# A change to a kernel

A Trainium2 kernel in raw Bass. Each change is traced through the code before it is run; then its result is given, and at the end why.

## The inputs

From the reference program:

~~~python
D_MODEL = 2048
BATCH = 1
SEQ = 256
DEPTH = 1
CHUNK = 64
HEAD_DIM = 64
D_MIX = D_MODEL
A_WIDTH = D_MIX // 4
B_WIDTH = D_MIX // 4
C_WIDTH = D_MIX // 4
D_WIDTH = D_MIX - A_WIDTH - B_WIDTH - C_WIDTH
A_HEADS = A_WIDTH // HEAD_DIM
B_HEADS = B_WIDTH // HEAD_DIM
C_HEADS = C_WIDTH // (2 * HEAD_DIM)
A_DECAY_LORA = 64
A_ICLR_LORA = 64
A_GATE_LORA = 128
B_LEFT_CHUNKS = 8
B_BAND = (B_LEFT_CHUNKS + 1) * CHUNK
REL_CLIP = 128
T5_BUCKETS = 32
T5_MAX_DIST = 128
Q_BLOCK = 128
CONV_WIDTH = 3
N_GROUPS = 4
EXPERTS_PER_GROUP = 8
N_EXPERTS = N_GROUPS * EXPERTS_PER_GROUP
TOP_K_IN_GROUP = 2
EXPERT_HIDDEN = 256
RMS_EPS = 1e-6
RWKV_GN_EPS = 64e-5
SUBLN_EPS = 1e-5
NEG_INF = -1e30
A_COLS = 3 * A_WIDTH + A_DECAY_LORA + A_ICLR_LORA + A_GATE_LORA
B_COLS = 3 * B_WIDTH
C_COLS = 3 * C_WIDTH
D_COLS = 3 * D_WIDTH
IN_COLS = A_COLS + B_COLS + C_COLS + D_COLS
kernel_name = "hybrid_parallel_heads_streaming_encoder"
~~~

The reference program's inputs, by name, type and shape:

~~~text
x: float32 [1, 256, 2048]
w_in: float32 [1, 2048, 6400]
w_out: float32 [1, 2048, 2048]
norm_mix: float32 [1, 2048]
norm_ffn: float32 [1, 2048]
norm_final: float32 [2048]
rwkv_mu: float32 [1, 1792]
rwkv_w0: float32 [1, 512]
rwkv_w2: float32 [1, 64, 512]
rwkv_a0: float32 [1, 512]
rwkv_a2: float32 [1, 64, 512]
rwkv_g2: float32 [1, 128, 512]
rwkv_k_k: float32 [1, 512]
rwkv_k_a: float32 [1, 512]
rwkv_r_k: float32 [1, 8, 64]
rwkv_gn_w: float32 [1, 512]
rwkv_gn_b: float32 [1, 512]
band_rel_bias: float32 [1, 8, 257]
t5_rel_bias: float32 [32, 4]
diff_lambda_q1: float32 [1, 64]
diff_lambda_k1: float32 [1, 64]
diff_lambda_q2: float32 [1, 64]
diff_lambda_k2: float32 [1, 64]
diff_subln_w: float32 [1, 128]
conv_w: float32 [1, 3, 512]
router_group_w: float32 [1, 2048, 4]
router_group_b: float32 [1, 4]
router_expert_w: float32 [1, 2048, 32]
router_expert_b: float32 [1, 32]
expert_w_gate: float32 [1, 32, 2048, 256]
expert_w_up: float32 [1, 32, 2048, 256]
expert_w_down: float32 [1, 32, 256, 2048]
~~~

## The kernel

This version passes the check below. Parts that the changes do not touch are left out, as marked.

~~~python
from contextlib import ExitStack
import math
import numpy as np
import concourse.bass as bass
from concourse import mybir
P = 128
SEQ, DM = 256, 2048
NM = SEQ // P
KT = DM // P
CH = 64
HD = 64
AW = DM // 4
AT = AW // P
A_COLS = 3 * AW + 64 + 64 + 128
IN_COLS = A_COLS + 9 * AW
U = 256
UA, UX = A_COLS // U, 3 * AW // U
NU_IN = IN_COLS // U
NU_OUT = DM // U
NGR, NEX, EH = 4, 8, 256
NS = 4
NW = 6
CAP = 64
NPAIR = NEX // 2
ROUNDS = SEQ // CAP
REL = 128
T5B = 32
SPAN = SEQ + P
NEG = -1e30
LAM_INIT = 0.8 - 0.6 * math.exp(-0.3 * 0)
DECAY_C = math.exp(-0.5)
def t5_onehot():
    starts = [(-255, 15), (-90, 14), (-63, 13), (-45, 12), (-31, 11), (-22, 10), (-15, 9), (-11, 8),
              (-7, 7), (-6, 6), (-5, 5), (-4, 4), (-3, 3), (-2, 2), (-1, 1), (0, 0), (1, 17), (2, 18),
              (3, 19), (4, 20), (5, 21), (6, 22), (7, 23), (8, 24), (12, 25), (16, 26), (23, 27),
              (32, 28), (46, 29), (64, 30), (91, 31)]
    t = np.zeros((T5B, SPAN), np.float32)
    for n, (r, b) in enumerate(starts):
        end = starts[n + 1][0] if n + 1 < len(starts) else SPAN - 255
        t[b, r + 255:min(end, SPAN - 255) + 255] = 1.0
    return t
def constants():
# ... lines 43 to 54 left out
    before = i < j
    slot = np.broadcast_to(np.arange(P), (P, P))
    down = np.broadcast_to(np.arange(NEX, 0, -1), (P, NEX))
    parts = [ident, ident[::-1], gram.reshape(P, -1), levels[:, 0], levels_t.reshape(P, -1), headones,
             before, slot, down]
    return np.concatenate([np.asarray(a, np.float32) for a in parts], 1)
def build(nc, A, out):
    f32, i32 = mybir.dt.float32, mybir.dt.int32
    ALU, ACT, AX = mybir.AluOpType, mybir.ActivationFunctionType, mybir.AxisListType.X
    ctx = ExitStack()
    with ctx:
        def sb(name, shape, dt=f32):
            return ctx.enter_context(nc.sbuf_tensor(name, shape, dt))
        def sem(name):
            return ctx.enter_context(nc.semaphore(name))
        ring = sb("ring", [P, NS, KT * U])
        KB = 256
        arena = sb("arena", [P, 123 * KB + 64])
        arena_base = nc.sbuf_base - (123 * KB + 64) * 4
        def at_r(name, kb, *shape):
            return nc.alloc_sbuf_tensor_at(name, [P] + list(shape), mybir.dt.float32r,
                                           offset=arena_base + int(kb * 1024))
        def at(kb, *shape):
            n = int(np.prod(shape))
            v = arena[:, int(kb * KB):int(kb * KB) + n]
            names = " ".join(f"d{i}" for i in range(len(shape)))
            if len(shape) == 1:
                return v
            return v.rearrange(f"p ({names}) -> p {names}", **{f"d{i}": s for i, s in enumerate(shape) if i})
# ... lines 84 to 95 left out
        AR = at(73, AT, 2, SEQ)
        nat = at(81, 3, NM, AW)
        NK = at(32, 16, 2, 2, P)
        X, XT = at(64, 16, P), at(93, 16, P)
        CT = at(101, 4, P)
        T1 = at(103, 2, 4, P)
        Gs, Us = at(103, 8, HD), at(105, 8, HD)
        S = [at(101, AT, 2 * HD), at(70, AT, 2 * HD)]
# ... lines 104 to 110 left out
        EX = at(78, 2, 2, 3 * P)
        PT = at(84, 2, 3, P)
# ... lines 113 to 128 left out
        NCONST = 14 * P + NEX
        const = sb("const", [P, NCONST])
        o = 0
        def cut(n):
            nonlocal o
            o += n
            return const[:, o - n:o]
# ... lines 136 to 140 left out
        headones, before, slot_ix = cut(P), cut(P), cut(P)
# ... lines 142 to 179 left out
        bank = [ctx.enter_context(nc.psum_tensor(f"bank{i}", [P, 512], f32)) for i in range(8)]
        K, PJ = bank[:6], bank[6:]
        rel_dram = nc.dram_tensor("rel_scratch", [8, 512], f32)
        t5_dram = nc.dram_tensor("t5_scratch", [4, SPAN], f32)
# ... lines 184 to 190 left out
        names = """logit_dif exp_done goh_done h_half oB_ev oC_ev lam_exp masked owo_used ohi_done olo_done
# ... lines 192 to 196 left out
            rt_ps rank_ps route_done dconv low_used high_used sel_done ga_ps
            ga_ev coef_ps coef_ev th_done h_done hT_ps hT_ev yg_act yg_dve selT_ps selT_ev sct_ps sct_ev go""".split()
        s = {n: sem(n) for n in names}
        class Steps:
            def __init__(self, eng, own):
                self.eng, self.own, self.count = eng, own, {}
            def __call__(self, ins, signal=None):
                g = signal if signal is not None else self.own
                self.count[g] = self.count.get(g, 0) + 1
                ins.then_inc(g, 1)
                self.eng.wait_ge(g, self.count[g])
# ... lines 208 to 212 left out
        NFRONT = NU_IN + NU_OUT
        NU_GROUP = 3 * NEX
        assert NU_GROUP % NW == 0
        NUQ = 12
        NSP = len(osplit)
        NAUX = 8
        def unit_bytes(k):
            return 32 if k % NUQ < 8 else 16
        def landed(k):
            return sum(unit_bytes(n) for n in range(k % NW, k + 1, NW))
        LAND = [landed(NU_GROUP - NW + i) for i in range(NW)]
        def slot(n):
            return n % NS
        def unit_ap(n):
            return ring[:, slot(n), :]
# ... lines 228 to 234 left out
        def bc(v, n=P):
            return bass.AP(v.tensor, v.offset, [[0, n]] + [list(a) for a in v.ap])
        def cols(v):
            return v.rearrange("l (t p) -> p (l t)", p=P)
        NCH, ITEMS = 4, 12
        def maps(i):
            return 2 if i < NCH else 1
        def mx_count(i):
            return 3 * sum(maps(n) for n in range(i + 1))
        @block.sync
        def _(sp):
            for m in range(NM):
                sp.dma_start(xs[:, m, :], x_v[m]).then_inc(x_ld[m], 16)
            for n in range(NFRONT):
                if n >= NS:
                    if n - NS < NU_IN:
                        sp.wait_ge(s["units_used"], n - NS + 1)
                    else:
                        sp.wait_ge(s["olo_done"], 2 * (n - NS + 1 - NU_IN))
                dst = unit_ap(n).rearrange("p (t c) -> p t c", t=KT)
                if n < NU_IN:
                    src = w_in_v[:, :, order[n] * U:(order[n] + 1) * U]
                else:
                    src = w_out_v[:, :, (n - NU_IN) * U:(n - NU_IN + 1) * U]
                sp.dma_start(dst, src).then_inc(ring_ld[slot(n)], 16)
# ... lines 260 to 263 left out
            def group(i, g):
                for k in range(NU_GROUP):
# ... lines 266 to 275 left out
                    if u < 8:
# ... lines 277 to 279 left out
                        sp.dma_start(d[:, 1], wu_v[g][h][u // 4][:, :, cols_]).then_inc(ld, 16)
                    else:
                        sp.dma_start(dst.rearrange("p (a n) -> p a n", a=2),
                                     wd_v[g][h][(u - 8) // 2][u % 2]).then_inc(ld, 16)
# ... lines 284 to 295 left out
        NPAR = 18
        @block.gpsimd
        def _(pool):
# ... lines 299 to 310 left out
            def rsqrt(t):
                pool.wait_ge(s["var_ready"], step.count.get(s["rstd_done"], 0) + 1)
                half = mhalf[:, 0:1]
                if len(t.shape) == 3:
                    half = half.unsqueeze(2)
                step(nc.gpsimd.tensor_tensor(t, t, half.to_broadcast(list(t.shape)), ALU.pow), s["rstd_done"])
# ... lines 317 to 353 left out
            for l in range(1, 6):
                for q in range(4):
                    n = (l - 1) * 4 + q
                    if n == 0:
                        pool.wait_ge(s["gram_ev"], 16)
                    else:
                        pool.wait_ge(s["t1_ps"], n)
                    src = NK[:, 4 * q:4 * q + 4, 0, 0, :]
# ... lines 362 to 386 left out
        def _(act):
            step = Steps(act, act_)
            A_ = nc.scalar.activation
            def copy(dst, src, signal=None, **kw):
                step(A_(dst, src, ACT.Copy, **kw), signal)
# ... lines 392 to 396 left out
            def evac(n, dst, **kw):
                act.wait_ge(s["units_used"], n + 1)
                copy(dst, PJ[n % 2][:, :].rearrange("p (a b) -> p a b", a=2), s["pj_evac"], **kw)
# ... lines 400 to 436 left out
            for i in range(20):
# ... lines 438 to 441 left out
                if i % 4 == 3:
                    u = i // 4
                    evac(nB + u, B_dst[u], scale=HD ** -0.5 if u < 2 else 1.0)
            evac(nB + 5, B_dst[5])
            for c in range(4):
                pb = CH * (c % 2)
                act.wait_ge(s["g_ps"], c + 1)
                copy(Gs[pb:pb + CH], K[0][pb:pb + CH, :].rearrange("p (h v) -> p h v", h=8), s["gs_ev"])
                evac(nC + c, C_dst[c], scale=HD ** -0.5 if c < 2 else 1.0)
            for i in (4, 5):
                evac(nC + i, C_dst[i])
            for m in range(NM):
                act.wait_ge(s["yt_ps"], m + 1)
                copy(yT[:, 0:4, m * P:(m + 1) * P], K[4 + m][:, :].rearrange("p (c n) -> p c n", c=4), s["yt_ev"])
            def exps(i):
                for j in range(maps(i)):
                    for m in range(NM):
                        act.wait_ge(s["mx_done"], mx_count(i))
                        lo, hi = P * m, P * m + P * (m + 1)
                        if i >= 2:
                            act.wait_ge(s["pt_ps"], i - 1)
                        step(A_(EX[:, i % 2, j, lo:hi], K[2 * (i % 2) + j][:, lo:hi], ACT.Exp,
                                bias=nmx[:, i % 2, j, m:m + 1], accum_out=rsum[:, i % 2, j, m:m + 1]), s["ex_done"])
            def pt_copy(i):
                act.wait_ge(s["pt_ps"], i + 1)
                if i >= 2:
                    act.wait_ge(s["o_ps"], i - 1)
                copy(PT[:, i % 2], K[4][:, 0:3 * P].rearrange("p (a b) -> p a b", a=3), s["pt_ev"])
            def out_squares(i):
                act.wait_ge(s["o_ps"], i + 1)
                if i >= 1:
                    act.wait_ge(s["yc_done"], i)
                for m in range(NM):
                    step(A_(th_junk[:, 0:P], PJ[i % 2][:, m * P:(m + 1) * P], ACT.Square,
                            accum_out=cst[:, m, 0:1]), s["osq_done"])
            def out_copy(i):
                act.wait_ge(s["oT_ps"], i + 1)
                copy(yT[:, 8 + i, :], K[5][:, 0:SEQ], s["oC_ev"])
            th_junk = at(72, P)
            exps(0)
            for i in range(ITEMS):
                if i + 1 < ITEMS:
                    exps(i + 1)
                pt_copy(i)
                if 0 <= i - 1 < NCH:
                    out_squares(i - 1)
                if 0 <= i - 2 < NCH:
                    out_copy(i - 2)
            act.wait_ge(s["oB_ev"], 8)
            for t in range(0, 4 * AT, 4):
                step(A_(yTr[:, 0, t:t + 4, :], yT[:, t:t + 4, :], ACT.Copy), s["yhi_done"])
            for i in range(2 * NU_OUT):
                n = NU_IN + i // 2
                act.wait_ge(ring_ld[slot(n)], 16 * (n // NS + 1))
                if i >= NSP:
                    act.wait_ge(s["owo_used"], i - NSP + 1)
                step(A_(osplit[i % NSP][:, 0, :], unit_ap(n)[:, (i % 2) * (KT * U // 2):(i % 2 + 1) * (KT * U // 2)],
                        ACT.Copy), s["ohi_done"])
            for b in range(8):
                act.wait_ge(s["xt2_ps"], b + 1)
                copy(xT[:, 2 * b:2 * b + 2, :], bank[b][:, :].rearrange("p (t n) -> p t n", t=2), s["xt2_ev"])
            act.wait_ge(s["logit_dif"], 1)
            step(A_(e_dif[:, :, 0:NGR], e_dif[:, :, 0:NGR], ACT.Exp), s["exp_done"])
            act.wait_ge(s["logit_dif"], 2)
            step(A_(e_dif[:, :, NGR:], e_dif[:, :, NGR:], ACT.Exp), s["exp_done"])
            act.wait_ge(s["route_done"], 1)
            def selT_copy(q, par):
                act.wait_ge(s["selT_ps"], q + 1)
                A_(SelT[:, par], bank[1][:, 0:2 * P].rearrange("p (m n) -> p m n", m=2),
                   ACT.Copy).then_inc(s["selT_ev"], 1)
            def xg_copy(q, par, b, bk):
                act.wait_ge(s["ga_ps"], q * 4 + (b + 1))
                A_(xg[:, par, 4 * b:4 * b + 4, :], bk[:, :].rearrange("p (t n) -> p t n", t=4),
                   ACT.Copy).then_inc(s["ga_ev"], 1)
            def group(i):
                for h in range(2):
                    q = i * 2 + h
                    def tanh(st_):
                        for n in ("low_used", "high_used"):
                            act.wait_ge(s[n], i * NU_GROUP + (NW + NUQ * h + 4 * st_ + 4))
                        A_(th[:, st_, :], bank[2 + st_][:, 0:EH], ACT.Tanh, scale=0.5).then_inc(s["th_done"], 1)
                    def hT_copy(st_):
                        act.wait_ge(s["hT_ps"], q * 2 + (st_ + 1))
                        A_(hT[:, st_], bank[0][:, 0:2 * P].rearrange("p (a b) -> p a b", a=2),
                           ACT.Copy).then_inc(s["hT_ev"], 1)
                    tanh(0)
                    hT_copy(0)
                    selT_copy(q + 1, (h + 1) % 2)
                    tanh(1)
                    xg_copy(q + 1, (h + 1) % 2, 0, bank[1])
                    xg_copy(q + 1, (h + 1) % 2, 1, bank[0])
                    xg_copy(q + 1, (h + 1) % 2, 2, bank[1])
                    hT_copy(1)
                    xg_copy(q + 1, (h + 1) % 2, 3, bank[1])
                    for n in ("low_used", "high_used"):
                        act.wait_ge(s[n], i * NU_GROUP + (NW + NUQ * (h + 1)))
                    for n in range(2):
                        A_(yg[:, n * 512:(n + 1) * 512], bank[4 + n][:, :], ACT.Copy).then_inc(s["yg_act"], 1)
            act.sem_inc(s["hT_ev"], 1)
            selT_copy(0, 0)
            for b in range(4):
                xg_copy(0, 0, b, bank[(b + 1) % 2])
            with act.Fori(0, NGR) as j:
                group(j)
            more = act.value_load(ovi[0:1, 0:1], min_val=0, max_val=1)
            with act.If(more):
                with act.Fori(1, ROUNDS) as r:
                    with act.Fori(0, NGR) as j:
                        group(r * NGR + j)
        @block.tensor
        def _(pe):
            MM = nc.tensor.matmul
            def T(dst, src):
                return nc.tensor.transpose(dst, src, ident)
            pe.wait_ge(const_ld, 16)
            for b in range(8):
                for m in range(NM):
                    if b == 0:
                        pe.wait_ge(s["xs_done"], m + 1)
                    for t in (2 * b, 2 * b + 1):
                        ins = T(bank[b][:, (t % 2) * SEQ + m * P:(t % 2) * SEQ + (m + 1) * P], xs[:, m, t::KT])
                ins.then_inc(s["xt_ready"], 1)
            pe.wait_ge(s["xt_done"], 8)
            def project(n, natural=False):
                pe.wait_ge(ring_ld[slot(n)], 16 * (n // NS + 1))
                if n >= 2:
                    pe.wait_ge(s["pj_evac"], n - 1)
                w = unit_ap(n).rearrange("p (t c) -> p t c", t=KT)
                for h in range(2):
                    for t in range(KT):
                        a, b = (xT[:, t, h * P:(h + 1) * P], w[:, t, :]) if natural else \
                            (w[:, t, h * P:(h + 1) * P], xT[:, t, :])
                        ins = MM(PJ[n % 2][:, h * U:(h + 1) * U], a, b, start=t == 0, stop=t == KT - 1)
                ins.then_inc(s["units_used"], 1)
            for n in range(UA + 2):
                project(n)
                if n == 2:
                    pe.wait_ge(par_ld, 16 * NPAR)
                    MM(K[0][0:4, 0:SPAN], t5t[:, :], t5h, start=True, stop=True).then_inc(s["t5_ps"], 1)
            pe.wait_ge(s["t5_ev"], 1)
            pe.wait_ge(s["tanhA"], 2)
            for c in range(AT):
                MM(K[c // 2][:, (c % 2) * SEQ:(c % 2 + 1) * SEQ], lora[0:64, c * P:(c + 1) * P], mA[0:64, 12, :],
                   start=True, stop=True)
                MM(K[2 + c // 2][:, (c % 2) * SEQ:(c % 2 + 1) * SEQ], lora[64:128, c * P:(c + 1) * P],
                   mA[64:128, 12, :], start=True, stop=True)
            pe.wait_ge(s["sgA"], 1)
            for m in range(NM):
                ins = MM(K[4 + m][:, :], mA[:, 13, m * P:(m + 1) * P], g2[:, :], start=True, stop=True)
            ins.then_inc(s["lora_ps"], 1)
            project(UA + 2)
            pe.wait_ge(s["kr_done"], 1)
            pe.wait_ge(s["lora_ev"], 8)
            for c in range(AT):
                ins = MM(K[c // 2][:, (c % 2) * SEQ:(c % 2 + 1) * SEQ], headones, kmod[:, c, :], start=True, stop=True)
            ins.then_inc(s["kkn_ps"], 1)
            for n in range(UA + 3, UA + 6):
                project(n)
            pe.wait_ge(s["prep_done"], 1)
            pe.wait_ge(s["g_ev"], 2)
            for m in range(NM):
                for c in range(AT):
                    ins = MM(K[5][:, m * 8 + 2 * c:m * 8 + 2 * c + 2], mA[:, 4 + c, m * P:(m + 1) * P],
                             headones[:, 0::HD], start=True, stop=True)
            ins.then_inc(s["bon_ps"], 1)
            pe.wait_ge(s["bon_ev"], 1)
            for i, src in enumerate((bh, kh, mA[:, 8:12, :])):
                for m in range(NM):
                    for c in range(AT):
                        ins = T(K[2 * i + m][:, c * P:(c + 1) * P], src[:, c, m * P:(m + 1) * P])
                    ins.then_inc(s["nat_ps"], 1)
            for pr in range(16):
# ... lines 614 to 616 left out
                if pr < 4:
                    pe.wait_ge(s["nat_ev"], pr + 1)
                else:
                    pe.wait_ge(s["gram_ev"], pr - 3)
                MM(K[pr % 4][:, 0:2 * P], bh[rows, c, tok], AR[rows, c, :, tok], start=True, stop=True)
# ... lines 622 to 633 left out
            def t1(i):
                q = i % 4
                pe.wait_ge(s["ct_done"], i + 1)
                pe.wait_ge(s["n_ev"], 4)
                if i >= 4:
                    pe.wait_ge(s["xu_ev"], 2 * (i - 3))
                if i >= 2:
                    pe.wait_ge(s["t1_ev"], i - 1)
                for k in range(4):
                    ins = MM(K[i % 2][:, k * P:(k + 1) * P], CT[:, k, :], X[:, 4 * q + k, :], start=True, stop=True)
                ins.then_inc(s["t1_ps"], 1)
            def xu(i):
                q = i % 4
                pe.wait_ge(s["t1_ev"], i + 1)
                if i >= 1:
                    pe.wait_ge(s["xu_ev"], 2 * i)
                for k in range(4):
                    MM(K[2][:, k * P:(k + 1) * P], XT[:, 4 * q + k, :], T1[:, i % 2, k, :], start=True, stop=True)
                for k in range(4):
                    ins = MM(K[3][:, k * P:(k + 1) * P], T1[:, i % 2, k, :], XT[:, 4 * q + k, :], start=True, stop=True)
                ins.then_inc(s["xu_ps"], 1)
# ... lines 655 to 668 left out
                def keys_of(h):
                    return slice(HD * (h % 2), HD * (h % 2) + HD)
# ... lines 671 to 712 left out
            def operands(i, j):
                if i >= NCH:
                    h = i - NCH
                    rows, c = slice(HD * (h % 2), HD * (h % 2) + HD), h // 2
                    return qB[rows, c, :], kB[rows, c, :], biasB[:, h, :]
                rows = slice(HD * j, HD * j + HD)
                return qC[rows, i, :], kC[rows, i, :], biasC[:, i, :]
            def scores(i):
                for j in range(maps(i)):
                    q_, k_, bias_ = operands(i, j)
                    b_ = K[2 * (i % 2) + j]
                    if i >= 2:
                        pe.wait_ge(s["ex_done"], mx_count(i - 2) // 3 * 2)
                    MM(b_[:, 0:P], flip, bias_[:, 0:P], start=True, stop=False)
                    MM(b_[:, 0:P], q_[:, 0:P], k_[:, 0:P], start=False, stop=True)
                    MM(b_[:, P:3 * P], flip, bias_[:, P:3 * P], start=True, stop=False)
                    ins = MM(b_[:, P:3 * P], q_[:, P:2 * P], k_, start=False, stop=True)
                ins.then_inc(s["sc_ps"], 1)
            def transpose_probs(i):
                pe.wait_ge(s["pn_done"], i + 1)
                if i >= 1:
                    pe.wait_ge(s["pt_ev"], i)
                for k in range(3):
                    ins = T(K[4][:, k * P:(k + 1) * P], EX[:, i % 2, 0, k * P:(k + 1) * P])
                ins.then_inc(s["pt_ps"], 1)
            def values(i):
# ... lines 739 to 744 left out
                if i < NCH:
# ... lines 746 to 748 left out
                    MM(bk[:, P:2 * P], pt[:, 2, :], v_[:, 1, :], start=False, stop=True).then_inc(s["o_ps"], 1)
                else:
                    h = i - NCH
                    o_, v_ = bk[HD * (h % 2):HD * (h % 2) + HD, :], vB[:, :, h * HD:(h + 1) * HD]
# ... lines 753 to 755 left out
            def transpose_out(i):
                pe.wait_ge(s["yc_done"], i + 1)
                if i >= 1:
                    pe.wait_ge(s["oC_ev"], i)
                for m in range(NM):
                    ins = T(K[5][:, m * P:(m + 1) * P], yc[:, m, :])
                ins.then_inc(s["oT_ps"], 1)
# ... lines 763 to 789 left out
                            MM(o_, yTr[:, 0, tt, tok], w[:, 0, t, :], start=tt == 0, stop=False)
                            MM(o_, yTr[:, 0, tt, tok], w[:, 1, t, :], start=False, stop=False)
                            ins = MM(o_, yTr[:, 1, tt, tok], w[:, 0, t, :], start=False, stop=tt == KT - 1)
                    ins.then_inc(s["owo_used"], 1)
            pe.wait_ge(s["wo_ev"], NU_OUT)
            for b in range(8):
                for m in range(NM):
                    if b == 0:
                        pe.wait_ge(s["xn2_done"], m + 1)
                    for t in (2 * b, 2 * b + 1):
                        ins = T(bank[b][:, (t % 2) * SEQ + m * P:(t % 2) * SEQ + (m + 1) * P], xn2[:, m, t::KT])
                ins.then_inc(s["xt2_ps"], 1)
            pe.wait_ge(s["xt2_ev"], 8)
            pe.wait_ge(par2_ld, 16 * 4)
            for m in range(NM):
                for t in range(KT):
                    ins = MM(bank[0][:, m * 36:(m + 1) * 36], xT[:, t, m * P:(m + 1) * P], rw[:, t, :],
                             start=t == 0, stop=t == KT - 1)
            ins.then_inc(s["rt_ps"], 1)
            pe.wait_ge(s["goh_done"], 1)
            R = bank[1]
            MM(R[:, 0:NP16], before, pm[:, 0, :], start=True, stop=True)
            MM(R[:, NP16:2 * NP16], ones[:, :], pm[:, 0, :], start=True, stop=False)
            MM(R[:, NP16:2 * NP16], before, pm[:, 1, :], start=False, stop=True)
            MM(R[:, 2 * NP16:3 * NP16], ones[:, :], pm[:, 0, :], start=True, stop=False)
            MM(R[:, 2 * NP16:3 * NP16], ones[:, :], pm[:, 1, :], start=False, stop=True).then_inc(s["rank_ps"], 1)
            def sel_transpose(q):
                pe.wait_ge(s["sel_done"], q + 1)
                for m in range(NM):
                    ins = T(bank[1][:, m * P:(m + 1) * P], Sel[:, m, :])
                ins.then_inc(s["selT_ps"], 1)
            def coefs(hq):
                for a in range(2):
                    for m in range(NM):
                        ins = MM(bank[0][CAP * a:CAP * a + CAP, 0:2], Sel[:, m, CAP * a:CAP * a + CAP],
                                 cw8[:, m, 4 * hq + 2 * a:4 * hq + 2 * a + 2], start=m == 0, stop=m == NM - 1)
                    ins.then_inc(s["coef_ps"], 1)
            def gather(b, bk):
                for k in range(4):
                    t = 4 * b + k
                    for m in range(NM):
                        ins = MM(bk[:, k * P:(k + 1) * P], xn2[:, m, t::KT], Sel[:, m, :], start=m == 0,
                                 stop=m == NM - 1)
                ins.then_inc(s["ga_ps"], 1)
            def scatter(par, n, m, bk):
                MM(bk[:, :], SelT[:, par, m, :], yg[:, n * 512:(n + 1) * 512], start=True,
                   stop=True).then_inc(s["sct_ps"], 1)
            def group(i):
                for h in range(2):
                    q = i * 2 + h
                    nxt, prv = (h + 1) % 2, (h + 1) % 2
                    def gate_up(st_, c):
                        k = NUQ * h + 4 * st_ + c
                        pe.wait_ge(moe_ld[k % NW], i * LAND[k % NW] + landed(k))
                        w = wslot[k % NW].rearrange("p (k a t n) -> p k a t n", k=2, a=2, t=4)
                        for t in range(4):
                            for a, used in enumerate(("low_used", "high_used")):
                                ins = MM(bank[2 + st_][CAP * a:CAP * a + CAP, :], xg[:, h, 4 * c + t, CAP * a:CAP * a + CAP],
                                         w[:, :, a, t, :], start=c == 0 and t == 0, stop=c == 3 and t == 3)
                                if t == 3:
                                    ins.then_inc(s[used], 1)
                    def hidden(st_):
                        pe.wait_ge(s["h_done"], q * 2 + (st_ + 1))
                        for k in range(2):
                            ins = T(bank[0][:, k * P:(k + 1) * P], hb[:, st_, k * P:(k + 1) * P])
                        ins.then_inc(s["hT_ps"], 1)
                    def down(st_, k):
                        kk = NUQ * h + 8 + 2 * st_ + k
                        pe.wait_ge(moe_ld[kk % NW], i * LAND[kk % NW] + landed(kk))
                        w = wslot[kk % NW].rearrange("p (a n) -> p a n", a=2)
                        for n in range(4):
                            for a, used in enumerate(("low_used", "high_used")):
                                ins = MM(bank[4 + n][CAP * a:CAP * a + CAP, :], hT[:, st_, k, CAP * a:CAP * a + CAP],
                                         w[:, a, n * 512:(n + 1) * 512], start=st_ == 0 and k == 0,
                                         stop=st_ == 1 and k == 1)
                                if n == 3:
                                    ins.then_inc(s[used], 1)
                    gate_up(0, 0)
                    gate_up(0, 1)
                    pe.wait_ge(s["yg_act"], q * 2 + 1)
                    pe.wait_ge(s["selT_ev"], q + 1)
                    pe.wait_ge(s["hT_ev"], q * 2 + 1)
                    pe.wait_ge(s["ga_ev"], q * 4 + 4)
                    scatter(prv, 0, 0, bank[0])
                    scatter(prv, 0, 1, bank[1])
                    gate_up(0, 2)
                    pe.wait_ge(s["yg_act"], q * 2 + 2)
                    pe.wait_ge(s["sct_ev"], q * 8 + 1)
                    scatter(prv, 1, 0, bank[0])
                    pe.wait_ge(s["sct_ev"], q * 8 + 2)
                    scatter(prv, 1, 1, bank[1])
                    gate_up(0, 3)
                    pe.wait_ge(s["yg_dve"], q * 2 + 1)
                    pe.wait_ge(s["sct_ev"], q * 8 + 3)
                    scatter(prv, 2, 0, bank[0])
                    pe.wait_ge(s["sct_ev"], q * 8 + 4)
                    scatter(prv, 2, 1, bank[1])
                    gate_up(1, 0)
                    pe.wait_ge(s["sct_ev"], q * 8 + 5)
                    hidden(0)
                    gate_up(1, 1)
                    pe.wait_ge(s["yg_dve"], q * 2 + 2)
                    pe.wait_ge(s["sct_ev"], q * 8 + 6)
                    scatter(prv, 3, 0, bank[1])
                    pe.wait_ge(s["hT_ev"], q * 2 + 2)
                    scatter(prv, 3, 1, bank[0])
                    gate_up(1, 2)
                    pe.wait_ge(s["sct_ev"], q * 8 + 7)
                    sel_transpose(q + 1)
                    pe.wait_ge(s["sct_ev"], q * 8 + 8)
                    coefs(nxt)
                    gate_up(1, 3)
                    pe.wait_ge(s["selT_ev"], q + 3)
                    gather(0, bank[1])
                    down(0, 0)
                    pe.wait_ge(s["coef_ev"], q + 2)
                    gather(1, bank[0])
                    pe.wait_ge(s["ga_ev"], q * 4 + 5)
                    gather(2, bank[1])
                    down(0, 1)
                    pe.wait_ge(s["ga_ev"], q * 4 + 6)
                    hidden(1)
                    pe.wait_ge(s["ga_ev"], q * 4 + 7)
                    gather(3, bank[1])
                    pe.wait_ge(s["hT_ev"], q * 2 + 3)
                    down(1, 0)
                    down(1, 1)
            pe.sem_inc(s["low_used"], NW)
            pe.sem_inc(s["high_used"], NW)
            sel_transpose(0)
            coefs(0)
            pe.wait_ge(s["selT_ev"], 2)
            gather(0, bank[1])
            pe.wait_ge(s["coef_ev"], 1)
            gather(1, bank[0])
            for b in (2, 3):
                pe.wait_ge(s["ga_ev"], b - 1)
                gather(b, bank[(b + 1) % 2])
            with pe.Fori(0, NGR) as j:
                group(j)
            more = pe.value_load(ovi[0:1, 0:1], min_val=0, max_val=1)
            with pe.If(more):
                with pe.Fori(1, ROUNDS) as r:
                    with pe.Fori(0, NGR) as j:
                        group(r * NGR + j)
            q = more * (2 * NGR * (ROUNDS - 1)) + 2 * NGR
            pe.wait_ge(s["yg_act"], q * 2 + 2)
            pe.wait_ge(s["yg_dve"], q * 2 + 2)
            for i in range(8):
                if i >= 2:
                    pe.wait_ge(s["sct_ev"], q * 8 + (i - 1))
                scatter(1, i // 2, i % 2, bank[i % 2])
        @block.vector
        def _(v):
            step = Steps(v, dve)
            V = nc.vector
            TT, TS, STT = V.tensor_tensor, V.tensor_scalar, V.scalar_tensor_tensor
            def norm(src, dst, gain, junk, m, signal=None):
                step(V.tensor_tensor_reduce(junk, src, src, 1.0, 0.0, ALU.mult, ALU.add, st[:, m:m + 1]))
                step(TS(st[:, m:m + 1], st[:, m:m + 1], 1.0 / DM, 1e-6, ALU.mult, ALU.add), s["var_ready"])
                v.wait_ge(s["rstd_done"], step.count[s["var_ready"]])
                step(STT(dst, src, st[:, m:m + 1], gain, ALU.mult, ALU.mult), signal)
            for m in range(NM):
                v.wait_ge(x_ld[m], 16)
                if m == 0:
                    v.wait_ge(gain_ld, 16)
                norm(xs[:, m, :], xs[:, m, :], gain1, junk1, m, s["xs_done"])
            v.wait_ge(par_ld, 16 * NPAR)
            step(TS(omu[:, :], mu[:, :], -1.0, 1.0, ALU.mult, ALU.add), s["prep"])
            step(TS(w0h[:, :], w0h[:, :], 0.5, None, ALU.mult), s["prep"])
            step(TS(a0h[:, :], a0h[:, :], 0.5, None, ALU.mult), s["prep"])
            step(TS(ok_a[:, :], k_a[:, :], -1.0, 1.0, ALU.mult, ALU.add), s["prep"])
            for i in range(2):
                step(V.tensor_tensor_reduce(lamv[:, 2 * i, :], lamv[:, 2 * i, :], lamv[:, 2 * i + 1, :], 1.0, 0.0,
                                            ALU.mult, ALU.add, lam[:, i:i + 1]), s["prep"])
            step(TS(subw[:, :], subw[:, :], 1.0 - LAM_INIT, None, ALU.mult), s["prep"])
            step(V.tensor_copy(relx[:, 0:P], relt[:, 2 * REL:2 * REL + 1].to_broadcast([8, P])), s["relx_done"])
            step(V.tensor_copy(relx[:, P - 1:P - 1 + 2 * REL + 1], relt[:, ::-1]), s["relx_done"])
            step(V.tensor_copy(relx[:, 3 * P:4 * P], relt[:, 0:1].to_broadcast([8, P])), s["relx_done"])
            v.wait_ge(s["pool_pad"], 2)
            for i in range(14):
                v.wait_ge(s["pj_evac"], i // 2 + 1)
                step(TS(mA[:, i, :], pA[:, i, 1:W1], omu[:, i:i + 1], None, ALU.mult))
                step(STT(mA[:, i, :], pA[:, i, 0:SEQ], mu[:, i:i + 1], mA[:, i, :], ALU.mult, ALU.add), s["mixA"])
            r_, k_, v_ = mA[:, 0:4, :], mA[:, 4:8, :], mA[:, 8:12, :]
            v.wait_ge(s["tanhA"], 2)
            step(TS(mA[:, 13, :], mA[:, 13, :], 0.5, 0.5, ALU.mult, ALU.add), s["sgA"])
            for c in range(AT):
                step(TS(kk[:, c, :], k_[:, c, :], k_k[:, c:c + 1], None, ALU.mult))
            step(TT(kmod, kk, kk, ALU.mult), s["kr_done"])
            v.wait_ge(s["lora_ev"], 8)
            step(TS(decay, decay, -0.5 * DECAY_C, -0.5 * DECAY_C, ALU.mult, ALU.add), s["decay_done"])
            step(TS(iclr, iclr, 0.5, 0.5, ALU.mult, ALU.add))
            v.wait_ge(s["knorm_done"], 2)
            step(TS(kmod, kmod, 1e-12, None, ALU.max))
            step(V.reciprocal(kmod, kmod))
            step(TT(kk, kk, kmod, ALU.mult))
            for c in range(AT):
                step(TS(kmod[:, c, :], iclr[:, c, :], k_a[:, c:c + 1], ok_a[:, c:c + 1], ALU.mult, ALU.add))
            step(TT(kmod, kmod, k_, ALU.mult))
            for c in range(AT):
                step(STT(k_[:, c, :], r_[:, c, :], r_k[:, c:c + 1], kmod[:, c, :], ALU.mult, ALU.mult))
# ... lines 992 to 1035 left out
            for c in range(4):
# ... lines 1037 to 1039 left out
                if c < 3:
                    v.wait_ge(s["s_ps"], c + 1)
                    for e in range(2):
# ... lines 1043 to 1045 left out
                        if c == 0:
                            step(V.tensor_copy(new, ps))
                        else:
                            step(TT(new, ps, old, ALU.add))
                        step(TT(new, new, pend[part, :, c:c + 1].to_broadcast([HD, AT, HD]), ALU.mult), s["s_ev"])
# ... lines 1051 to 1080 left out
            def scores(i):
                v.wait_ge(s["sc_ps"], i + 1)
                for j in range(maps(i)):
                    if i >= 2:
                        v.wait_ge(s["ex_done"], mx_count(i - 2) // 3 * 2)
                    for m in range(NM):
                        lo, hi = P * m, P * m + P * (m + 1)
                        step(V.tensor_reduce(mx[:, i % 2, j, m:m + 1], K[2 * (i % 2) + j][:, lo:hi], AX, ALU.max),
                             s["mx_done"])
                    step(TS(nmx[:, i % 2, j, :], mx[:, i % 2, j, :], -1.0, None, ALU.mult), s["mx_done"])
            def normalise(i):
# ... lines 1092 to 1096 left out
                for m in range(NM):
                    lo, hi = P * m, P * m + P * (m + 1)
                    E0, E1 = EX[:, b, 0, lo:hi], EX[:, b, 1, lo:hi]
                    step(TS(E0, E0, rinv[:, b, 0, m:m + 1], None, ALU.mult),
                         s["pn_done"] if n == 1 and m == 1 else None)
                    if n == 2:
                        step(STT(E0, E1, rinv[:, b, 1, m:m + 1], E0, ALU.mult, ALU.add),
                             s["pn_done"] if m == 1 else None)
            def output(i):
                if i >= NCH:
# ... lines 1107 to 1116 left out
                for m in range(NM):
                    step(STT(yc[:, m, :], PJ[i % 2][:, m * P:(m + 1) * P], cst[:, m, 1:2], subw[:, :], ALU.mult,
                             ALU.mult), s["yc_done"] if m == 1 else None)
            scores(0)
            for i in range(ITEMS + 1):
# ... lines 1122 to 1132 left out
            def add_out(u):
                v.wait_ge(s["owo_used"], 2 * u + 2)
                for m in range(NM):
                    t = x2[:, m, u * U:(u + 1) * U]
                    step(TT(t, t, K[2 * (u % 2) + m][:, 0:U], ALU.add), s["wo_ev"] if m == 1 else None)
            for i in range(2 * NU_OUT):
                n = NU_IN + i // 2
# ... lines 1140 to 1153 left out
            def b4(t, n):
                return t.to_broadcast([P, NM, n])
            def r(i):
                return rt[:, :, i:i + 1]
            def first_max(dst, val, best, n):
                step(TT(eq[:, :, 0:n], val, b4(best, n), ALU.is_equal))
                step(TT(eq[:, :, 0:n], eq[:, :, 0:n], down8[:, NEX - n:NEX].unsqueeze(1).to_broadcast([P, NM, n]),
                        ALU.mult))
                step(V.tensor_reduce(r(15), eq[:, :, 0:n], AX, ALU.max))
                step(TT(dst, eq[:, :, 0:n], b4(r(15), n), ALU.is_equal))
            lgg = lg[:, :, 0:NGR]
            step(V.tensor_reduce(r(0), lgg, AX, ALU.max))
            step(TT(e_dif[:, :, 0:NGR], lgg, b4(r(0), NGR), ALU.subtract), s["logit_dif"])
            first_max(goh[:, :, :], lgg, r(0), NGR)
            e_all = lg[:, :, NGR:36].rearrange("p m (g e) -> p m g e", g=NGR)
            for m in range(NM):
                step(TT(e32[:, m], e_all[:, m], goh[:, m, :].unsqueeze(2).to_broadcast([P, NGR, NEX]), ALU.mult))
                step(V.tensor_reduce(esel[:, m, :], e32[:, m].rearrange("p g e -> p e g"), AX, ALU.add))
            step(V.tensor_reduce(r(1), esel[:, :, :], AX, ALU.max))
            step(TT(e_dif[:, :, NGR:], esel[:, :, :], b4(r(1), NEX), ALU.subtract), s["logit_dif"])
            v.wait_ge(s["exp_done"], 2)
            step(V.tensor_reduce(r(2), e_dif[:, :, 0:NGR], AX, ALU.add))
            step(V.reciprocal(r(3), r(2)))
            epv = e_dif[:, :, NGR:]
            step(V.tensor_reduce(r(4), epv, AX, ALU.max))
            first_max(oh[:, :, :], epv, r(4), NEX)
            step(STT(ep[:, :, :], oh[:, :, :], -2.0, epv, ALU.mult, ALU.add))
            step(V.tensor_reduce(r(5), ep[:, :, :], AX, ALU.max))
            step(TT(r(6), r(4), r(5), ALU.add))
            step(V.reciprocal(r(7), r(6)))
            step(TT(r(7), r(7), r(3), ALU.mult))
            step(TT(r(8), r(4), r(7), ALU.mult))
            step(TT(r(9), r(5), r(7), ALU.mult))
            step(TT(cw8[:, :, :], oh[:, :, :], b4(r(8), NEX), ALU.mult))
            first_max(oh2[:, :, :], ep[:, :, :], r(5), NEX)
            step(TT(oh[:, :, :], oh[:, :, :], oh2[:, :, :], ALU.add))
            step(V.tensor_reduce(in_pair[:, :, :], oh[:, :, :].rearrange("p m (q e) -> p m q e", e=2), AX, ALU.max))
            for m in range(NM):
                step(TT(pm[:, m, :].rearrange("p (g q) -> p g q", g=NGR),
                        goh[:, m, :].unsqueeze(2).to_broadcast([P, NGR, NPAIR]),
                        in_pair[:, m, :].unsqueeze(1).to_broadcast([P, NGR, NPAIR]), ALU.mult),
                     s["goh_done"] if m == NM - 1 else None)
            step(TT(oh2[:, :, :], oh2[:, :, :], b4(r(9), NEX), ALU.mult))
            step(TT(cw8[:, :, :], cw8[:, :, :], oh2[:, :, :], ALU.add))
            for n in range(4):
                step(V.memset(yg[:, n * 512:(n + 1) * 512], 0.0), s["yg_act"] if n < 2 else s["yg_dve"])
            step(V.memset(SelT[:, 1], 0.0), s["selT_ev"])
            step(V.memset(keys[:, :, ROUNDS * NP16:], -1.0))
            v.wait_ge(s["rank_ps"], 1)
            step(TS(gk[:, :, :], bank[1][:, 0:2 * NP16].rearrange("p (m g) -> p m g", m=2), 1.0, None, ALU.add))
            step(TT(gk[:, :, :], gk[:, :, :], pm[:, :, :], ALU.mult))
            for n in range(ROUNDS):
                step(TS(keys[:, :, n * NP16:(n + 1) * NP16], gk[:, :, :], -1.0 - CAP * n, None, ALU.add))
            step(TS(ovf[:, 0:NP16], bank[1][:, 2 * NP16:3 * NP16], float(CAP), None, ALU.is_gt))
            step(V.tensor_reduce(ovf[:, NP16:NP16 + 1], ovf[:, 0:NP16], AX, ALU.max))
            step(V.tensor_copy(ovi[:, :], ovf[:, NP16:NP16 + 1]), s["route_done"])
            def select(col):
                TT(Sel[:, :, :].rearrange("p m (a c) -> p m a c", a=2),
                   slot_ix[:, 0:CAP].unsqueeze(1).unsqueeze(1).to_broadcast([P, NM, 2, CAP]),
                   keys[:, :, bass.ds(col, 2)].unsqueeze(3).to_broadcast([P, NM, 2, CAP]),
                   ALU.is_equal).then_inc(s["sel_done"], 1)
            def coef_copy(q, par):
                v.wait_ge(s["coef_ps"], q * 2 + 2)
                TS(coef[:, par, :], bank[0][:, 0:2], 0.5, None, ALU.mult).then_inc(s["coef_ev"], 1)
            def add_scattered(q, n, m, bk):
                v.wait_ge(s["sct_ps"], q * 8 + (2 * n + m + 1))
                t = x2[:, m, n * 512:(n + 1) * 512]
                TT(t, t, bk[:, :], ALU.add).then_inc(s["sct_ev"], 1)
            def group(i):
                for h in range(2):
                    q = i * 2 + h
                    def gating(st_):
                        v.wait_ge(s["th_done"], q * 2 + (st_ + 1))
                        b = bank[2 + st_]
                        STT(hb[:, st_, :], th[:, st_, :], 1.0, b[:, 0:EH], ALU.add, ALU.mult).then_inc(s["h_half"], 1)
                        v.wait_ge(s["h_half"], q * 2 + (st_ + 1))
                        STT(hb[:, st_, :], hb[:, st_, :], coef[:, h, st_:st_ + 1], b[:, EH:2 * EH], ALU.mult,
                            ALU.mult).then_inc(s["h_done"], 1)
                    v.wait_ge(s["ga_ps"], q * 4 + 4)
                    select(q * 2 + 2)
                    add_scattered(q, 0, 0, bank[0])
                    add_scattered(q, 0, 1, bank[1])
                    add_scattered(q, 1, 0, bank[0])
                    add_scattered(q, 1, 1, bank[1])
                    v.wait_ge(s["coef_ev"], q + 1)
                    gating(0)
                    add_scattered(q, 2, 0, bank[0])
                    add_scattered(q, 2, 1, bank[1])
                    add_scattered(q, 3, 0, bank[1])
                    add_scattered(q, 3, 1, bank[0])
                    coef_copy(q + 1, (h + 1) % 2)
                    gating(1)
                    for n in ("low_used", "high_used"):
                        v.wait_ge(s[n], i * NU_GROUP + (NW + NUQ * (h + 1)))
                    for n in range(2, 4):
                        V.tensor_copy(yg[:, n * 512:(n + 1) * 512], bank[4 + n][:, :]).then_inc(s["yg_dve"], 1)
            select(0)
            coef_copy(0, 0)
            with v.Fori(0, NGR) as j:
                group(j)
            more = v.value_load(ovi[0:1, 0:1], min_val=0, max_val=1)
            with v.If(more):
                with v.Fori(1, ROUNDS) as r_:
                    with v.Fori(0, NGR) as j:
                        group(r_ * NGR + j)
            q = more * (2 * NGR * (ROUNDS - 1)) + 2 * NGR
            for i in range(8):
                add_scattered(q, i // 2, i % 2, bank[i % 2])
            v.wait_ge(s["sct_ev"], q * 8 + 8)
            v.wait_ge(gain3_ld, 16)
            for m in range(NM):
                norm(x2[:, m, :], xn2[:, m, :], gain3, junk2, m, s["go"])
INPUTS = ["x", "w_in", "w_out", "norm_mix", "norm_ffn", "norm_final", "rwkv_mu", "rwkv_w0", "rwkv_w2", "rwkv_a0",
         "rwkv_a2", "rwkv_g2", "rwkv_k_k", "rwkv_k_a", "rwkv_r_k", "rwkv_gn_w", "rwkv_gn_b", "band_rel_bias",
         "t5_rel_bias", "diff_lambda_q1", "diff_lambda_k1", "diff_lambda_q2", "diff_lambda_k2", "diff_subln_w",
         "conv_w", "router_group_w", "router_group_b", "router_expert_w", "router_expert_b", "expert_w_gate",
         "expert_w_up", "expert_w_down"]
def kernel(**inputs):
    import concourse.bacc as bacc
    from concourse.bass_utils import run_bass_kernel_spmd
    nc = bacc.Bacc("TRN2", target_bir_lowering=False, num_devices=1)
    arrays, A = {}, {}
    given = {n: np.ascontiguousarray(inputs[n]) for n in INPUTS}
    given["const"] = constants()
    given["t5_onehot"] = t5_onehot()
    for name, a in given.items():
        arrays[f"in_{name}"] = a
        A[name] = nc.dram_tensor(f"in_{name}", a.shape, mybir.dt.from_np(a.dtype), kind="ExternalInput").ap()
    out = nc.dram_tensor("out", (1, SEQ, DM), mybir.dt.float32, kind="ExternalOutput").ap()
    build(nc, A, out)
    r = run_bass_kernel_spmd(nc, [arrays], core_ids=[0])
    return r.results[0]["out"]
~~~

## The check

Each version is built for the chip and then run in the instruction-level simulator with its race detector on. The run must end, and the outputs must be finite and agree with the reference within bounds. A version can fail by a data race, a semaphore race, a deadlock, NaN or inf, wrong values, a read of memory that it has not written, or a refusal by the build. The simulator fills memory that was never written with NaN and refuses most reads of bytes that still belong to an earlier tile.

## Change 1, to the kernel above

~~~diff
--- before.py
+++ after.py
@@ -526,13 +526,13 @@
                            ACT.Copy).then_inc(s["hT_ev"], 1)
                     tanh(0)
                     hT_copy(0)
+                    tanh(1)
                     selT_copy(q + 1, (h + 1) % 2)
-                    tanh(1)
                     xg_copy(q + 1, (h + 1) % 2, 0, bank[1])
                     xg_copy(q + 1, (h + 1) % 2, 1, bank[0])
                     xg_copy(q + 1, (h + 1) % 2, 2, bank[1])
+                    xg_copy(q + 1, (h + 1) % 2, 3, bank[1])
                     hT_copy(1)
-                    xg_copy(q + 1, (h + 1) % 2, 3, bank[1])
                     for n in ("low_used", "high_used"):
                         act.wait_ge(s[n], i * NU_GROUP + (NW + NUQ * (h + 1)))
                     for n in range(2):
@@ -864,53 +864,36 @@
                                          stop=st_ == 1 and k == 1)
                                 if n == 3:
                                     ins.then_inc(s[used], 1)
-                    gate_up(0, 0)
-                    gate_up(0, 1)
-                    pe.wait_ge(s["yg_act"], q * 2 + 1)
+                    for c in range(4):
+                        gate_up(0, c)
                     pe.wait_ge(s["selT_ev"], q + 1)
                     pe.wait_ge(s["hT_ev"], q * 2 + 1)
                     pe.wait_ge(s["ga_ev"], q * 4 + 4)
-                    scatter(prv, 0, 0, bank[0])
-                    scatter(prv, 0, 1, bank[1])
-                    gate_up(0, 2)
-                    pe.wait_ge(s["yg_act"], q * 2 + 2)
-                    pe.wait_ge(s["sct_ev"], q * 8 + 1)
-                    scatter(prv, 1, 0, bank[0])
-                    pe.wait_ge(s["sct_ev"], q * 8 + 2)
-                    scatter(prv, 1, 1, bank[1])
-                    gate_up(0, 3)
-                    pe.wait_ge(s["yg_dve"], q * 2 + 1)
-                    pe.wait_ge(s["sct_ev"], q * 8 + 3)
-                    scatter(prv, 2, 0, bank[0])
-                    pe.wait_ge(s["sct_ev"], q * 8 + 4)
-                    scatter(prv, 2, 1, bank[1])
+                    for n in range(4):
+                        pe.wait_ge(s["yg_act" if n < 2 else "yg_dve"], q * 2 + (n % 2 + 1))
+                        for m in range(NM):
+                            if n:
+                                pe.wait_ge(s["sct_ev"], q * 8 + (2 * n + m - 1))
+                            scatter(prv, n, m, bank[m])
                     gate_up(1, 0)
-                    pe.wait_ge(s["sct_ev"], q * 8 + 5)
+                    pe.wait_ge(s["sct_ev"], q * 8 + 8)
                     hidden(0)
-                    gate_up(1, 1)
-                    pe.wait_ge(s["yg_dve"], q * 2 + 2)
-                    pe.wait_ge(s["sct_ev"], q * 8 + 6)
-                    scatter(prv, 3, 0, bank[1])
+                    for c in range(1, 4):
+                        gate_up(1, c)
+                    sel_transpose(q + 1)
                     pe.wait_ge(s["hT_ev"], q * 2 + 2)
-                    scatter(prv, 3, 1, bank[0])
-                    gate_up(1, 2)
-                    pe.wait_ge(s["sct_ev"], q * 8 + 7)
-                    sel_transpose(q + 1)
-                    pe.wait_ge(s["sct_ev"], q * 8 + 8)
                     coefs(nxt)
-                    gate_up(1, 3)
                     pe.wait_ge(s["selT_ev"], q + 3)
                     gather(0, bank[1])
-                    down(0, 0)
                     pe.wait_ge(s["coef_ev"], q + 2)
                     gather(1, bank[0])
                     pe.wait_ge(s["ga_ev"], q * 4 + 5)
                     gather(2, bank[1])
-                    down(0, 1)
-                    pe.wait_ge(s["ga_ev"], q * 4 + 6)
-                    hidden(1)
                     pe.wait_ge(s["ga_ev"], q * 4 + 7)
                     gather(3, bank[1])
+                    down(0, 0)
+                    down(0, 1)
+                    hidden(1)
                     pe.wait_ge(s["hT_ev"], q * 2 + 3)
                     down(1, 0)
                     down(1, 1)
@@ -1235,12 +1218,12 @@
                     add_scattered(q, 0, 1, bank[1])
                     add_scattered(q, 1, 0, bank[0])
                     add_scattered(q, 1, 1, bank[1])
+                    add_scattered(q, 2, 0, bank[0])
+                    add_scattered(q, 2, 1, bank[1])
+                    add_scattered(q, 3, 0, bank[0])
+                    add_scattered(q, 3, 1, bank[1])
                     v.wait_ge(s["coef_ev"], q + 1)
                     gating(0)
-                    add_scattered(q, 2, 0, bank[0])
-                    add_scattered(q, 2, 1, bank[1])
-                    add_scattered(q, 3, 0, bank[1])
-                    add_scattered(q, 3, 1, bank[0])
                     coef_copy(q + 1, (h + 1) % 2)
                     gating(1)
                     for n in ("low_used", "high_used"):
~~~

### Trace

1. The hunks, in order.
 - ACT `group`: `tanh(1)` moves ahead of `selT_copy(q + 1, ...)`, and `xg_copy(..., 3, bank[1])` moves ahead of `hT_copy(1)`. Touched: banks 0, 1 and 3, `th`, `SelT`, `xg`, `hT`; semaphores th_done, selT_ev, ga_ev, hT_ev.
 - PE `group`, first part: all four `gate_up(0, c)` now precede the waits on selT_ev, hT_ev and ga_ev. The eight scatters follow in one loop on `bank[m]`, then `gate_up(1, 0)`, a wait on sct_ev for `q * 8 + 8`, and `hidden(0)`.
 - PE, second part: `gate_up(1, 1..3)`, `sel_transpose`, `coefs`, four gathers, `down(0, 0)`, `down(0, 1)`, `hidden(1)`. The wait `ga_ev >= q * 4 + 6` is gone.
 - DVE `group`: the last four `add_scattered` move before `gating(0)`, and the two for n=3 swap banks (0, then 1).

2. Scatter loop against the DVE. PE issues n=0: m=0 in bank 0, m=1 in bank 1, up to n=3 in the same banks. DVE reads n=3, m=0 from `bank[0]` and m=1 from `bank[1]`, so the two sides match. For n=1, m=0 the wait is `sct_ev >= 8q+1`, the evacuation of the last bank 0 scatter. For n=3, m=1 it is 8q+6, which is n=2, m=1 in bank 1. Each overwrite therefore follows its evacuation. The yg waits are `yg_act` 2q+1 and 2q+2, then `yg_dve` 2q+1 and 2q+2, the same values as before. This part is ordered.

3. Does the new order make a cycle? PE at q runs the gate_ups, which depend on moe_ld and on nothing from this q. The scatters need yg from q-1, and DVE adds them without needing tanh. DVE then waits coef_ev q+1, which is present: `coef_copy(0, 0)` gives 1. `gating(0)` needs th_done 2q+1, and ACT gives it once low_used and high_used reach the count after `gate_up(0, 3)`. `hidden(0)` follows, then `hT_copy(0)` makes hT_ev 2q+2 (the extra one comes from `act.sem_inc`). `tanh(1)` needs `gate_up(1, 3)`, which PE issues before `sel_transpose`, so moving `tanh(1)` earlier blocks nobody. PE goes on to coefs, and DVE's `coef_copy` gives coef_ev q+2. ACT's selT_copy gives selT_ev q+3. The gathers and xg copies alternate. `hidden(1)` needs h_done 2q+2, from `gating(1)` after th_done 2q+2, already issued. No wait closes a circle.

4. Weight slots. The gate_up and down calls keep the order k = 0..7, 8..11 (plus 12h), so each `moe_ld` wait and each used count means what it did. The conditions inside the SP group are left out, but its consumers' order is unchanged.

5. Banks 0 and 1 in the second half.
 - `sel_transpose(q+1)` writes bank 1 after sct_ev 8q+8.
 - `coefs` writes bank 0 after hT_ev 2q+2, so after `hT_copy(0)` has read it.
 - `gather(0, bank[1])` follows selT_ev q+3, and `gather(1, bank[0])` follows coef_ev q+2.
 - `gather(2, bank[1])` follows ga_ev 4q+5, and `gather(3, bank[1])` follows 4q+7.
 - `hidden(1)` writes bank 0, last read by xg_copy b=1, whose count is 4q+6. The removed wait is covered, because PE has already waited for 4q+7 on the same semaphore.

6. Banks 2 to 7 and the hidden buffers. `down(0, 0)` reads `hT[:, 0]` after hT_ev 2q+2 and overwrites banks 4 to 7 after yg_act and yg_dve reached 2q+2 in the scatter loop. Bank 2 is rewritten by the next `gate_up(0, 0)` after h_done for both stages, and bank 3 likewise. `SelT[:, prv]` is read by all eight scatters before `sel_transpose` raises the selT_ps that selT_copy waits for.

7. Who orders the reads of `xg` in the early gate_ups? `gate_up(0, c)` reads `xg[:, h, 4 * c + t, ...]`, filled by xg_copy number c, whose ga_ev count is 4q+c+1. Before the change, c=0 and c=1 ran ahead of `pe.wait_ge(s["ga_ev"], q * 4 + 4)` while c=2 and c=3 came behind it. Now all four come ahead of it.
 Middle trip, q=3: the end of q=2 waited ga_ev 4*2+7 = 15 = 4q+3, covering c=0..2. For c=3 the count 16 is not waited. However, PE waited hT_ev 2*2+3 = 7 before `down(1, 0)`. In ACT's new order that increment belongs to `hT_copy(1)`, issued after xg_copy b=3. The Trainium skill's PSUM page calls the ScalarE queue strict FIFO and says attached updates fire on completion. That supports the order in the steady state, and explains the ACT swap.

8. First trip, q=0. No previous group body has run, so the guard has to come from the prologue:
 `for b in (2, 3): pe.wait_ge(s["ga_ev"], b - 1)`, then `gather(b, bank[(b + 1) % 2])`.
 PE waits ga_ev >= 1 before gather 2 and ga_ev >= 2 before gather 3. It then enters `group(0)` knowing only ga_ev >= 2. Reads in order: `gate_up(0, 0)` takes xg tiles 0..3 (count 1, covered); `gate_up(0, 1)` takes 4..7 (count 2, covered); `gate_up(0, 2)` takes 8..11, needing count 3; `gate_up(0, 3)` takes 12..15, needing count 4. Nothing PE has waited for gives 3 or 4.

9. Could another wait cover it? Inside `gate_up` the only wait is `moe_ld[k % NW]`, for k = 2 and 3 at i=0. Those are weight loads into the first NW = 6 slots, for which PE itself grants credit by `sem_inc(..., NW)`; they do not depend on ACT's xg copies in any printed line, though part of SP's code is left out. The hT_ev credit of step 7 is absent: ACT raises it once by `act.sem_inc(s["hT_ev"], 1)` before any xg_copy, and PE's wait for it now stands after these gate_ups anyway. The selT_ev 2 and coef_ev 1 waits precede gathers 2 and 3. The ACT copies b=2 and b=3 wait for ga_ps 3 and 4, raised by PE's gathers immediately before the gate_ups, so a PE read and an ACT write of the same SBUF bytes are unordered. This is a real gap.

10. What becomes of it? ACT must evacuate bank 1 and then bank 0 while PE proceeds with two gate_ups, and neither engine waits for the other. Even if ACT usually wins by time, a race detector looks for an ordering edge, and none exists for `xg[:, 0, 8:16]`. The unordered access is met at that read. The overflow rounds begin at q=8 with the steady-state edges and add nothing.

11. Weighing. Deadlock closes by step 3, the bank reuse by steps 2, 5 and 6, and no new operand shape appears for the build to refuse. The one fault is the first-trip read of `xg` in `gate_up(0, 2)` and `gate_up(0, 3)`, present on every schedule as a missing order. The forecast is a data race between ScalarE's xg copies and TensorE's matmuls at q=0.

Verdict before the run: it fails with a data race (chance of passing: 7 in 100).

### Result

The version failed with a data race.

~~~text
RaceCondition: Single-core race (core 0)
READ(arena) without proper synchronization with prior op WRITE(arena) which is Activation instruction #174, but this READ is only synchronized with Activation instructions through #173.
Prior Instruction I-1386 : ACT Activation wait:S[ga_ps]>=3 out=[dt.float32@arena_set+13312:[[31552, 128], [1, 512]]] in=[dt.float32@bank1_set:[[512, 128], [1, 512]], 0, 1, 0] func=ActivationFunctionType.Copy  update:S[ga_ev]++1
Current Instruction I-4401 :  PE Matmult wait:S[moe_ld2]>=R[PE_tmp_4398] out=[dt.float32@bank2_set:[[512, 64], [1, 512]]] in=[dt.float32@ring_set+8192:[[16384, 128], [2048, 2], [1, 256]], dt.float32@arena_set+13312:[[31552, 128], [1, 64]]] start_tensor_calc=False stop_tensor_calc=False tile_size=(128, 64) tile_position=(0, 0) 
  Fil
~~~

## Trying a fix

Step 8 found it: I-4401, with its wait on moe_ld2 and output in bank2, is `gate_up(0, 2)` reading `xg` tile 8. I-1386, ScalarE's #174, waits for ga_ps 3 and raises ga_ev to 3; PE has only ga_ev 2, matching #173. `gate_up(0, 3)` likewise lacks 4.

~~~diff
--- before.py
+++ after.py
@@ -866,8 +866,8 @@
                                     ins.then_inc(s[used], 1)
                     for c in range(4):
+                        pe.wait_ge(s["ga_ev"], q * 4 + (c + 1))
                         gate_up(0, c)
                     pe.wait_ge(s["selT_ev"], q + 1)
                     pe.wait_ge(s["hT_ev"], q * 2 + 1)
-                    pe.wait_ge(s["ga_ev"], q * 4 + 4)
                     for n in range(4):
                         pe.wait_ge(s["yg_act" if n < 2 else "yg_dve"], q * 2 + (n % 2 + 1))
~~~

Each `gate_up(0, c)` now follows the copy that fills its four tiles, in every trip. The last wait is `q * 4 + 4`, so the scatters keep their old guard on banks 0 and 1. The needed gathers were all issued earlier and their copies need nothing from these matmuls, so no circle arises. The grouped order stays. The remaining risk is a second fault in the reordered half that the first one hid. Chance of passing: 91 in 100.

The patched version passed the check.

The run confirms that the waits before each `gate_up(0, c)` order the `xg` reads and that the check finds no second fault; the patched version was not run on a chip. The patch cures the fault and keeps the grouped order. It gives up only the unordered overlap of `gate_up(0, 2)` and `gate_up(0, 3)` with their copies. A prologue wait for ga_ev 4 is another place, since hT_ev orders later trips.

## Why change 1 failed

The deciding rule comes from the code and the message: a reader on another engine needs a wait that orders it after the write, such as one on the writer's own count or, as `hT_ev` gives in later trips, on the attached increment of a later copy in the same engine's order. The Trainium skill's overview calls unsynchronised access between independent engines a real hazard, so a chip could read stale `xg` bytes (not run).

Before the change, `pe.wait_ge(s["ga_ev"], q * 4 + 4)` stood between `gate_up(0, 1)` and `gate_up(0, 2)`. The prologue's waits covered the first two reads, and this one covered the other two.

The trace in hindsight. The forecast was right. Step 8 decided it: PE leaves the prologue with ga_ev >= 2, while `gate_up(0, 2)` needs count 3. Recounted against the code, steps 2, 5 and 7 hold: 8q+6 for n=3, m=1; 4q+7 for gather 3; and at q=3 a wait for 15 plus hT_ev 7. The result confirms the race of `gate_up(0, 2)`. The one of `gate_up(0, 3)` in step 8 is not named but follows the same way, and the repair covers it. Step 9 leaned partly on left-out SP lines. The pass of the patched version supports steps 2 to 6, the absence of a deadlock and the bank order, under the simulator only.

To carry over. When a wait in a software-pipelined loop moves behind consumers it used to guard, check the first trip against the prologue's waits separately: an edge carried by the previous iteration's last wait is missing there.
